# Rebudgeting of on-chip memory in the expert phase: one more slot in the weight ring, with the gather and output row buffers cut to one each

A Trainium2 kernel in Tile, reviewed for correctness before it was run.

## The reference

~~~python
import jax, jax.numpy as jnp
from jax import lax
import numpy as np
D_MODEL = 1024
BATCH = 1
SEQ = 512
DEPTH = 1
D_MIX = D_MODEL
CONV_W = D_MIX // 4
LRU_W = (D_MIX - CONV_W) // 2
GLA_V = D_MIX - CONV_W - LRU_W
CONV_K = 31
LRU_CONV_K = 4
LRU_BLOCKS = 6
LRU_BW = LRU_W // LRU_BLOCKS
LRU_C = 8.0
GLA_HEADS = 4
GLA_DV = GLA_V // GLA_HEADS
GLA_DK = GLA_DV // 2
GLA_RANK = 16
GLA_TAU = 16.0
GLA_CHUNK = 64
IN_WIDTH = 2 * CONV_W + 2 * LRU_W + 2 * GLA_HEADS * GLA_DK + GLA_V + GLA_RANK + GLA_V
N_GROUPS = 4
EXPERTS_PER_GROUP = 4
TOP_K = 2
D_EXPERT = D_MODEL // 2
EPS = 1e-6
kernel_name = "hybrid_conv_rglru_gla_hmoe_adaln"
def rms_norm(x, g):
    xf = x.astype(jnp.float32)
    y = xf * lax.rsqrt(jnp.mean(xf * xf, axis=-1, keepdims=True) + EPS)
    return (y * g.astype(jnp.float32)).astype(x.dtype)
def layer_norm(x, g, b):
    xf = x.astype(jnp.float32)
    mu = jnp.mean(xf, axis=-1, keepdims=True)
    var = jnp.mean(jnp.square(xf - mu), axis=-1, keepdims=True)
    y = (xf - mu) * lax.rsqrt(var + EPS)
    return (y * g.astype(jnp.float32) + b.astype(jnp.float32)).astype(x.dtype)
def causal_dw_conv(x, w, b):
    k = w.shape[0]
    y = lax.conv_general_dilated(
        x, w[:, None, :].astype(x.dtype), window_strides=(1,), padding=((k - 1, 0),),
        dimension_numbers=("NWC", "WIO", "NWC"), feature_group_count=x.shape[-1])
    return y + b
def rg_lru(xb, w_a, b_a, w_i, b_i, lam):
    bsz, s, w = xb.shape
    xh = xb.reshape(bsz, s, LRU_BLOCKS, LRU_BW)
    r = jax.nn.sigmoid(jnp.einsum("bshi,hij->bshj", xh, w_a).reshape(bsz, s, w) + b_a)
    i = jax.nn.sigmoid(jnp.einsum("bshi,hij->bshj", xh, w_i).reshape(bsz, s, w) + b_i)
    log_a = -LRU_C * r.astype(jnp.float32) * jax.nn.softplus(-lam.astype(jnp.float32))
    a = jnp.exp(log_a)
    mult = jnp.sqrt(-jnp.expm1(2.0 * log_a))
    u = mult * (i * xb).astype(jnp.float32)
    def combine(left, right):
        a1, b1 = left
        a2, b2 = right
        return a1 * a2, a2 * b1 + b2
    _, h = lax.associative_scan(combine, (a, u), axis=1)
    return h.astype(xb.dtype)
def gla_chunked(q, k, v, lg):
    bsz, s, h, dk = q.shape
    n = s // GLA_CHUNK
    def chunk(t):
        return t.reshape(bsz, n, GLA_CHUNK, h, t.shape[-1]).transpose(0, 3, 1, 2, 4)
    q, k, v, lg = chunk(q) * (dk ** -0.5), chunk(k), chunk(v), chunk(lg)
    b = lax.cumsum(lg, axis=3)
    b_last = b[:, :, :, -1:, :]
    q_in = q * jnp.exp(b)
    k_in = k * jnp.exp(-b)
    mask = jnp.tril(jnp.ones((GLA_CHUNK, GLA_CHUNK), dtype=bool))
    scores = jnp.where(mask, jnp.einsum("bhncd,bhnjd->bhncj", q_in, k_in), 0.0)
    o_intra = jnp.einsum("bhncj,bhnje->bhnce", scores, v)
    kv = jnp.einsum("bhncd,bhnce->bhnde", k * jnp.exp(b_last - b), v)
    decay = jnp.exp(b_last[:, :, :, 0, :])
    def step(state, inp):
        d, kvn = inp
        return d[..., None] * state + kvn, state
    s0 = jnp.zeros((bsz, h, dk, v.shape[-1]), jnp.float32)
    _, s_prev = lax.scan(step, s0, (decay.transpose(2, 0, 1, 3), kv.transpose(2, 0, 1, 3, 4)))
    s_prev = s_prev.transpose(1, 2, 0, 3, 4)
    o = o_intra + jnp.einsum("bhncd,bhnde->bhnce", q_in, s_prev)
    return o.transpose(0, 2, 3, 1, 4).reshape(bsz, s, h, v.shape[-1])
def token_mix(h, w_in, conv_dw_w, conv_dw_b, conv_ln_g, conv_ln_b, lru_conv_w, lru_conv_b,
              lru_w_a, lru_b_a, lru_w_i, lru_b_i, lru_lam, gla_w_gate, gla_b_gate, gla_norm_g, w_out):
    bsz, s, _ = h.shape
    sizes = [CONV_W, CONV_W, LRU_W, LRU_W, GLA_HEADS * GLA_DK, GLA_HEADS * GLA_DK, GLA_V, GLA_RANK, GLA_V]
    z = h @ w_in
    cv_v, cv_g, lr_x, lr_y, q, k, v, g_lr, og = jnp.split(z, np.cumsum(sizes)[:-1].tolist(), axis=-1)
    u = cv_v * jax.nn.sigmoid(cv_g)
    u = causal_dw_conv(u, conv_dw_w, conv_dw_b)
    u = jax.nn.silu(layer_norm(u, conv_ln_g, conv_ln_b))
    r = rg_lru(causal_dw_conv(lr_x, lru_conv_w, lru_conv_b), lru_w_a, lru_b_a, lru_w_i, lru_b_i, lru_lam)
    r = r * jax.nn.gelu(lr_y)
    lg = jax.nn.log_sigmoid((g_lr @ gla_w_gate + gla_b_gate).astype(jnp.float32)) / GLA_TAU
    o = gla_chunked(q.reshape(bsz, s, GLA_HEADS, GLA_DK).astype(jnp.float32),
                    k.reshape(bsz, s, GLA_HEADS, GLA_DK).astype(jnp.float32),
                    v.reshape(bsz, s, GLA_HEADS, GLA_DV).astype(jnp.float32),
                    lg.reshape(bsz, s, GLA_HEADS, GLA_DK))
    o = rms_norm(o, gla_norm_g.reshape(GLA_HEADS, GLA_DV)).reshape(bsz, s, GLA_V).astype(h.dtype)
    o = o * jax.nn.silu(og)
    mixed = jnp.concatenate([u, r, o], axis=-1)
    return mixed @ w_out
def hier_moe(h, w_rg, b_rg, w_re, b_re, w_gate, w_up, w_down):
    hf = h.astype(jnp.float32)
    g_logits = hf @ w_rg.astype(jnp.float32) + b_rg.astype(jnp.float32)
    p_g = jax.nn.softmax(g_logits, axis=-1)
    g_star = jnp.argmax(g_logits, axis=-1)
    p_sel = jnp.take_along_axis(p_g, g_star[..., None], axis=-1)
    e_all = jnp.einsum("bsd,gde->bsge", hf, w_re.astype(jnp.float32)) + b_re.astype(jnp.float32)
    e_logits = jnp.take_along_axis(e_all, g_star[..., None, None], axis=2)[:, :, 0]
    top_v, top_i = lax.top_k(e_logits, TOP_K)
    top_w = jax.nn.softmax(top_v, axis=-1) * p_sel
    w_in_group = jnp.sum(jax.nn.one_hot(top_i, EXPERTS_PER_GROUP) * top_w[..., None], axis=-2)
    comb = (jax.nn.one_hot(g_star, N_GROUPS)[..., None] * w_in_group[..., None, :]).astype(h.dtype)
    y = jnp.zeros_like(h)
    for g in range(N_GROUPS):
        a = jnp.einsum("bsd,edf->bsef", h, w_gate[g])
        up = jnp.einsum("bsd,edf->bsef", h, w_up[g])
        hid = jax.nn.silu(a) * up * comb[:, :, g, :, None]
        y = y + jnp.einsum("bsef,efd->bsd", hid, w_down[g])
    return y
def setup_inputs(seed: int = 0) -> dict:
    key = jax.random.key(seed)
    ks = jax.random.split(key, 32)
    f32 = jnp.float32
    def nrm(k, shape, scale):
        return jax.random.normal(k, shape, f32) * scale
    L = DEPTH
    a0 = jax.random.uniform(ks[14], (L, LRU_W), f32, 0.9, 0.999)
    return {
        "x": nrm(ks[0], (BATCH, SEQ, D_MODEL), 1.0),
        "c": nrm(ks[1], (BATCH, D_MODEL), 1.0),
        "w_ada": nrm(ks[2], (L, D_MODEL, 6 * D_MODEL), 0.5 * D_MODEL ** -0.5),
        "b_ada": nrm(ks[3], (L, 6 * D_MODEL), 0.02),
        "g_mix": 1.0 + nrm(ks[4], (L, D_MODEL), 0.02),
        "w_in": nrm(ks[5], (L, D_MODEL, IN_WIDTH), D_MODEL ** -0.5),
        "conv_dw_w": nrm(ks[6], (L, CONV_K, CONV_W), CONV_K ** -0.5),
        "conv_dw_b": nrm(ks[7], (L, CONV_W), 0.02),
        "conv_ln_g": 1.0 + nrm(ks[8], (L, CONV_W), 0.02),
        "conv_ln_b": nrm(ks[9], (L, CONV_W), 0.02),
        "lru_conv_w": nrm(ks[10], (L, LRU_CONV_K, LRU_W), LRU_CONV_K ** -0.5),
        "lru_conv_b": nrm(ks[11], (L, LRU_W), 0.02),
        "lru_w_a": nrm(ks[12], (L, LRU_BLOCKS, LRU_BW, LRU_BW), LRU_BW ** -0.5),
        "lru_b_a": nrm(ks[13], (L, LRU_W), 0.02),
        "lru_w_i": nrm(ks[15], (L, LRU_BLOCKS, LRU_BW, LRU_BW), LRU_BW ** -0.5),
        "lru_b_i": nrm(ks[16], (L, LRU_W), 0.02),
        "lru_lam": jnp.log(a0) - jnp.log1p(-a0),
        "gla_w_gate": nrm(ks[17], (L, GLA_RANK, GLA_HEADS * GLA_DK), GLA_RANK ** -0.5),
        "gla_b_gate": nrm(ks[18], (L, GLA_HEADS * GLA_DK), 0.02),
        "gla_norm_g": 1.0 + nrm(ks[19], (L, GLA_V), 0.02),
        "w_out": nrm(ks[20], (L, D_MIX, D_MODEL), D_MIX ** -0.5),
        "g_ffn": 1.0 + nrm(ks[21], (L, D_MODEL), 0.02),
        "w_route_group": nrm(ks[22], (L, D_MODEL, N_GROUPS), D_MODEL ** -0.5),
        "b_route_group": nrm(ks[23], (L, N_GROUPS), 0.01),
        "w_route_expert": nrm(ks[24], (L, N_GROUPS, D_MODEL, EXPERTS_PER_GROUP), D_MODEL ** -0.5),
        "b_route_expert": nrm(ks[25], (L, N_GROUPS, EXPERTS_PER_GROUP), 0.01),
        "w_gate": nrm(ks[26], (L, N_GROUPS, EXPERTS_PER_GROUP, D_MODEL, D_EXPERT), D_MODEL ** -0.5),
        "w_up": nrm(ks[27], (L, N_GROUPS, EXPERTS_PER_GROUP, D_MODEL, D_EXPERT), D_MODEL ** -0.5),
        "w_down": nrm(ks[28], (L, N_GROUPS, EXPERTS_PER_GROUP, D_EXPERT, D_MODEL), D_EXPERT ** -0.5),
        "g_final": 1.0 + nrm(ks[29], (D_MODEL,), 0.02),
    }
def reference(x, c, w_ada, b_ada, g_mix, w_in, conv_dw_w, conv_dw_b, conv_ln_g, conv_ln_b,
              lru_conv_w, lru_conv_b, lru_w_a, lru_b_a, lru_w_i, lru_b_i, lru_lam,
              gla_w_gate, gla_b_gate, gla_norm_g, w_out, g_ffn, w_route_group, b_route_group,
              w_route_expert, b_route_expert, w_gate, w_up, w_down, g_final):
    c_act = jax.nn.silu(c)
    for l in range(DEPTH):
        mod = (c_act @ w_ada[l] + b_ada[l])[:, None, :]
        sh1, sc1, gt1, sh2, sc2, gt2 = jnp.split(mod, 6, axis=-1)
        h = rms_norm(x, g_mix[l]) * (1.0 + sc1) + sh1
        x = x + gt1 * token_mix(h, w_in[l], conv_dw_w[l], conv_dw_b[l], conv_ln_g[l], conv_ln_b[l],
                                lru_conv_w[l], lru_conv_b[l], lru_w_a[l], lru_b_a[l], lru_w_i[l],
                                lru_b_i[l], lru_lam[l], gla_w_gate[l], gla_b_gate[l], gla_norm_g[l],
                                w_out[l])
        h = rms_norm(x, g_ffn[l]) * (1.0 + sc2) + sh2
        x = x + gt2 * hier_moe(h, w_route_group[l], b_route_group[l], w_route_expert[l],
                               b_route_expert[l], w_gate[l], w_up[l], w_down[l])
    return rms_norm(x, g_final)
_drawn_inputs = setup_inputs
def setup_inputs(seed=0):
    import zlib
    import numpy as np
    out = dict(_drawn_inputs(seed))
    spreads = {}
    factors = {'b_ada': 2.698,
     'g_mix': 7.327,
     'conv_dw_b': 28.235,
     'conv_ln_g': 21.769,
     'conv_ln_b': 22.101,
     'lru_conv_b': 7.647,
     'lru_b_a': 8.0,
     'lru_b_i': 8.0,
     'gla_b_gate': 8.0,
     'gla_norm_g': 8.0,
     'g_ffn': 5.965,
     'b_route_group': 8.0,
     'b_route_expert': 8.0,
     'g_final': 8.977}
    for name, (base, spread) in spreads.items():
        noise = np.random.default_rng([zlib.crc32(name.encode()), seed]).standard_normal(out[name].shape)
        drawn = base * np.exp(spread * noise) if base else spread * noise
        out[name] = __import__('jax').numpy.asarray(drawn.astype(out[name].dtype))
    for name, factor in factors.items():
        out[name] = (out[name] * factor).astype(out[name].dtype)
    return out
~~~

## The kernel before

This version passed the check below.

Parts that the change does not touch are left out, as marked.

~~~python
from contextlib import ExitStack
import concourse.bass as bass
import concourse.tile as tile
from concourse import mybir
from concourse.masks import make_identity
from concourse._compat import with_exitstack
F32 = mybir.dt.float32
F32R = mybir.dt.float32r
BF16 = mybir.dt.bfloat16
U32 = mybir.dt.uint32
AF = mybir.ActivationFunctionType
ALU = mybir.AluOpType
AX = mybir.AxisListType
PSUM = bass.MemoryType.PSUM
P = 128
D = 1024
T = 512
NT = T // P
KD = D // P
NE = 16
DE = 512
KE = DE // P
EPS = 1e-6
CHUNK = 64
NCH = T // CHUNK
NH = 4
DK = 48
DV = 96
TAU = 16.0
CONV_K = 31
PADIDX = 4096.0
AHEAD = 3
NS = 3
NB = 5
ND = NE - NS
HALF = P // 2
HELD = 15
EARLY = 12
LAST = [(0, 0), (0, 1), (1, 0), (1, 1), (2, 0), (3, 0), (2, 1), (3, 1)]
# ... lines 40 to 47 left out
):
# ... lines 49 to 57 left out
    h2_dram = nc.dram_tensor("h2_rows", (T, D), F32, kind="Internal").ap()
    xo_dram = nc.dram_tensor("xo_rows", (T, D), F32, kind="Internal").ap()
    mod_dram = nc.dram_tensor("mod_rows", (4, D), F32, kind="Internal").ap()
    const = ctx.enter_context(tc.tile_pool(name="const", bufs=1))
    psum = ctx.enter_context(tc.tile_pool(name="psum", bufs=1, space=PSUM))
    def pbank(tag, bufs, name):
        return psum.tile([P, 512], F32, tag=tag, bufs=bufs, name=name)
# ... lines 65 to 76 left out
    ident = const.tile([P, P], F32, name="ident")
    make_identity(nc, ident)
    ones = const.tile([P, P], F32, name="ones")
    nc.vector.memset(ones, 1.0)
    mhalf = const.tile([P, 4], F32, name="mhalf")
    nc.vector.memset(mhalf, -0.5)
    posm = const.tile([P, NT, NE], F32, name="posm")
    wtab = const.tile([P, NT, NE, 3], BF16, name="wtab")
    ptab = const.tile([P, NT, 2], BF16, name="ptab")
    iota1 = const.tile([P, P], F32, name="iota1")
    neg = const.tile([P, 4], F32, name="neg")
    utri = const.tile([P, P], BF16, name="utri")
    onesb = const.tile([P, P], BF16, name="onesb")
    sidx = const.tile([P, NE], U32, name="sidx")
    swt = const.tile([P, NE], F32, name="swt")
    ltok = const.tile([P, 2], F32, name="ltok")
    cntmax = const.tile([1, 1], mybir.dt.int32, name="cntmax")
    limit = const.tile([1, 2], F32, name="limit")
# ... lines 95 to 99 left out
    def onehot(pool, po, name):
        oh = pool.tile([P, NT, P], BF16, tag="ohs", name=f"ohs{name}")
# ... lines 102 to 104 left out
    def slot_rows(hots, si, name):
# ... lines 106 to 111 left out
        return nc.vector.tensor_scalar(si, ptb[:, 0:len(hots)], PADIDX, None, ALU.add)
    def slot_weights(hots, tabs, sw, name):
        pwt = small(f"pwt{name}")
        for j, (oh, ta) in enumerate(zip(hots, tabs)):
# ... lines 116 to 128 left out
    def add_ring(n, name, side="right"):
        pool = ctx.enter_context(tc.tile_pool(name=name, bufs=n, side=side, reuse_waits="tile"))
        rings.extend([pool] * n)
        return pool
    front = fs.enter_context(tc.tile_pool(name="front", bufs=1))
    wrp = gs.enter_context(tc.tile_pool(name="wrp", bufs=4, side="right"))
    hp = gs.enter_context(tc.tile_pool(name="hp", bufs=1, side="right"))
    early = es.enter_context(tc.tile_pool(name="early", bufs=1, side="right"))
    cs = early.tile([P, KD], F32, name="cs")
    nc.sync.dma_start(cs, c[0].rearrange("(p k) -> p k", k=KD))
    gmr = hp.tile([3 * KD, P], F32, name="gmr")
    xin = []
    for i in range(NT):
        t = early.tile([P, D], F32, name=f"xin{i}", tag="xin", bufs=4)
# ... lines 143 to 146 left out
    zeros = hp.tile([P, NH * 16], F32, name="zeros")
    nc.vector.memset(zeros, 0.0)
    hth = hp.tile([P, KD, T], F32R, name="hth")
    htl = hp.tile([P, KD, T], F32R, name="htl")
    vt = hp.tile([P, P], F32, name="vt")
    a1 = hp.tile([P, KD], F32, name="a1")
    sh1 = hp.tile([P, KD], F32, name="sh1")
    ca32 = hp.tile([P, KD, 32], F32, name="ca32")
    ca = early.tile([P, KD], F32, name="ca")
# ... lines 156 to 158 left out
    xT = early.tile([P, KD, T], F32, name="xT")
    ss = early.tile([P, NT], F32, name="ss")
    rs = early.tile([P, NT], F32, name="rs")
# ... lines 162 to 166 left out
    def ada_load(c0, n):
        wa = early.tile([P, KD, 2, n], F32, tag=f"wa{n}", bufs=3 if n == P else 2, name=f"wa{c0}")
# ... lines 169 to 173 left out
    def ada_first(c0, n, wa, others=()):
# ... lines 175 to 179 left out
        sa = early.tile([P, 256], F32, tag="sa", bufs=2, name=f"sa{c0}")
# ... lines 181 to 186 left out
        sb = early.tile([P, 2, 4], F32, tag="sb", bufs=2, name=f"sb{c0}")[:, 0:m, :]
# ... lines 188 to 197 left out
    def h_chunks(c0, n):
        for k in range(c0 // P, (c0 + n) // P):
            hf = early.tile([P, T], F32, tag="hf", bufs=2, name=f"hf{k}")
# ... lines 201 to 204 left out
    for i in range(NT):
        junk = early.tile([P, D], BF16, tag="junk", bufs=1, name=f"junk{i}")
# ... lines 207 to 209 left out
        if i == NT - 1:
            pv = small("pv")
            nc.tensor.transpose(pv[:, :3 * KD], gmr, ident[:3 * KD, :3 * KD])
            gcol = hp.tile([P, 3, KD], F32, name="gcol")
# ... lines 214 to 244 left out
    def steps(name, cols, n, units=(), ntap=0, padded=False):
        raws_ = {}
        def parts(kd):
            if kd % 2 == 0:
                raws_[kd // 2] = wrp.tile([P, 2, 384], F32, tag="wr", bufs=3, name=f"raw_{name}{kd}")
                load_cols(raws_[kd // 2], w_in, kd // 2, cols)
            raw = raws_[kd // 2]
            hi = wrp.tile([P, 384], F32R, tag="wh", name=f"hi_{name}{kd}")
            lo = wrp.tile([P, 384], F32R, tag="wl", name=f"lo_{name}{kd}")
# ... lines 254 to 282 left out
    def load_first(kk):
        rc = early.tile([P, 2, 512], F32, tag="rc", bufs=3, name=f"rc{kk}")
        load_cols(rc, w_in, kk, [(0, 512)])
        rq = early.tile([P, 2, 208], F32, tag="rq", bufs=3, name=f"rq{kk}")
# ... lines 287 to 298 left out
    def split_first(kk):
        rc, rq = firsts[kk]
        for k in range(2):
            kd = kk * 2 + k
            hi = early.tile([P, 512], F32R, tag="ch", bufs=4, name=f"hi_cv{kd}")
            lo = early.tile([P, 512], F32R, tag="cl", bufs=4, name=f"lo_cv{kd}")
            hq = early.tile([P, 256], F32R, tag="qh", bufs=4, name=f"hi_q{kd}")
            lq = early.tile([P, 256], F32R, tag="ql", bufs=4, name=f"lo_q{kd}")
# ... lines 307 to 337 left out
    vecs = hp.tile([P, P], F32, name="vecs")
    nc.vector.memset(vecs, 0.0)
    R_CW, R_CB, R_LG, R_LB = 0, 62, 64, 66
    R_LCW, R_LCB, R_BA, R_BI, R_LAM, R_GB = 68, 80, 83, 86, 89, 92
# ... lines 342 to 354 left out
    gbn = hp.tile([P, 2], F32, name="gbn")
    nc.vector.tensor_scalar(gbn, vt[:, R_GB:R_GB + 2], -1.0, None, ALU.mult)
    wgp = hp.tile([P, 2 * P], F32, name="wgp")
# ... lines 358 to 361 left out
    gnb = hp.tile([P, NH * DV], F32, name="gnb")
    bda = hp.tile([P, 3, P], F32, name="bda")
    bdi = hp.tile([P, 3, P], F32, name="bdi")
# ... lines 365 to 372 left out
    io = early.tile([P, 256], mybir.dt.int32, tag="sa", bufs=2, name="io")[:, 0:P]
    with tc.issue_after(normed.ins):
        nc.gpsimd.iota(io, pattern=[[1, P]], base=1, channel_multiplier=0)
        nc.gpsimd.tensor_copy(iota1, io)
        pio = early.tile([P, 1], mybir.dt.int32, name="pio")
        nc.gpsimd.iota(pio, pattern=[[0, 1]], base=0, channel_multiplier=1)
        tio = early.tile([P, NT], mybir.dt.int32, name="tio")
# ... lines 380 to 389 left out
    mid = gs.enter_context(tc.tile_pool(name="mid", bufs=1, side="right", reuse_waits="tile"))
    tmp = gs.enter_context(tc.tile_pool(name="tmp", bufs=2, side="right", reuse_waits="tile"))
    gla = ls_.enter_context(tc.tile_pool(name="gla", bufs=1, side="right", reuse_waits="tile"))
    wbp = ls_.enter_context(tc.tile_pool(name="wbp", bufs=2, side="right", reuse_waits="tile"))
    def t512(name, tag="t", bufs=8):
        return tmp.tile([P, T], F32, tag=tag, bufs=bufs, name=name)
    pab = {}
    def ada_second(j, k):
# ... lines 398 to 400 left out
        wa = wbp.tile([P, 2048], F32, tag="wb", name=f"wb{j}{k}")
# ... lines 402 to 405 left out
        if k == KD - 1:
            sa = wbp.tile([P, 512], F32, tag="wb", name=f"sab{j}")
# ... lines 408 to 418 left out
    upad = mid.tile([P, 2, CONV_K - 1 + T], F32, name="upad")
    nc.vector.memset(upad[:, :, 0:CONV_K - 1], 0.0)
    cacc = mid.tile([P, 2, T], F32, name="cacc")
# ... lines 422 to 435 left out
    scanm = gla.tile([P, T], F32, name="scanm")
    nc.gpsimd.memset(scanm, 1.0)
    nc.gpsimd.memset(scanm.rearrange("p (n c) -> p n c", c=CHUNK)[:, :, 0:1], 0.0)
    at = [gla.tile([P, T], F32, name=f"at{h}") for h in range(NH)]
    bt = [gla.tile([P, NCH, DV], F32, name=f"bt{h}") for h in range(NH)]
    kdt = [[gla.tile([P, NT, P], F32, name=f"kdt{p}{o}") for o in range(2)] for p in range(2)]
    dec = [gla.tile([P, NCH], F32, name=f"dec{p}") for p in range(2)]
    nb = [gla.tile([P, T], F32, name=f"nb{p}") for p in range(2)]
    df = [gla.tile([P, T], F32, name=f"df{p}") for p in range(2)]
    vs = gla.tile([P, NT, NH * DV], F32, name="vs")
    cmask = gla.tile([P, CHUNK], U32, name="cmask")
    cm32 = gla.tile([P, CHUNK], F32, name="cm32")
# ... lines 448 to 453 left out
    cl = mid.tile([P, 3], F32, name="cl")
    ncl = mid.tile([P, 3], F32, name="ncl")
    lam = vt[:, R_LAM:R_LAM + 3]
    sp = [mid.tile([P, 3], F32, name=f"sp{i}") for i in range(4)]
# ... lines 458 to 513 left out
    xps, xb = [], [gla.tile([P, T], F32, name=f"xb{i}") for i in range(3)]
    ra = [gla.tile([P, T], F32, name=f"ra{i}") for i in range(3)]
    th = [gla.tile([P, T], F32, name=f"th{i}") for i in range(3)]
    hl = [mid.tile([P, T], F32, name=f"hl{i}") for i in range(3)]
    for i in range(3):
        xp = gla.tile([P, 3 + T], F32, name=f"xp{i}")
# ... lines 520 to 605 left out
    def load_out(half, n):
        t = ring0[half].tile([P, 4, 512], F32, tag="raw", name=f"raw_o{half}{n}")
# ... lines 608 to 613 left out
    on = mid.tile([P, NT, NH * DV], F32, name="on")
    nc.sync.dma_start(gnb, gla_norm_g[0].rearrange("(o g) -> o g", o=1).broadcast_to((P, NH * DV)))
    def gla_out(i):
# ... lines 617 to 623 left out
        oss = tmp.tile([P, NH], F32, tag="oss", name=f"oss{i}")
# ... lines 625 to 645 left out
    modp = ctx.enter_context(tc.tile_pool(name="modp", bufs=3, reuse_waits="tile"))
    ring0.append(add_ring(2, "ring0b", side="left"))
    add_ring(1, "ring0c", side="left")
    mix = lts.enter_context(tc.tile_pool(name="mix", bufs=1, reuse_waits="tile"))
    mth = mix.tile([P, KD, T], F32R, name="mth")
    mtl = mix.tile([P, KD, T], F32R, name="mtl")
# ... lines 652 to 656 left out
    def row_tile(name):
        return modp.tile([P, D], F32, tag="row", name=name)
    def bcast(dst, row):
        nc.sync.dma_start(dst, row.rearrange("(o n) -> o n", o=1).broadcast_to((P, D)))
    wr = front.tile([P, KD, 32], F32, name="wr")
    nc.gpsimd.memset(wr, 0.0)
    br = front.tile([1, 20], F32, name="br")
    gt1, a2, sh2 = (row_tile(n) for n in ("gt1", "a2", "sh2"))
    sh2r = front.tile([KD, P], F32, name="sh2r")
    sh2c = front.tile([P, KD], F32, name="sh2c")
    lgc = front.tile([P, 20], F32, name="lgc")
# ... lines 668 to 683 left out
    def mod_logits():
        psh = small("psh")
        nc.tensor.transpose(psh[:, 0:KD], sh2r, ident[:KD, :KD])
        nc.vector.tensor_copy(sh2c, psh[:, 0:KD])
        plc = small("plc")
# ... lines 689 to 694 left out
    o256 = mid.tile([P, P], F32, name="o256")
    nc.gpsimd.memset(o256, 1.0 / 256.0)
    crs = mid.tile([P, NT], F32, name="crs")
# ... lines 698 to 706 left out
    def ln_var():
# ... lines 708 to 715 left out
        for i in range(NT):
            nc.vector.tensor_scalar_mul(dg[:, i * P:(i + 1) * P], ident, crs[:, i:i + 1])
        ln["r"] = small("plr")
        nc.tensor.matmul(ln["r"], ones, dg, start=True, stop=True)
# ... lines 720 to 731 left out
    for i in range(NT):
        sog = tmp.tile([P, NH * DV], F32, tag="sog", bufs=2, name=f"sog{i}")
        act(sog, pz[i][:, :NH * DV], AF.Silu)
        nc.vector.tensor_tensor(on[:, i, :], on[:, i, :], sog, ALU.mult)
    def og_out(i):
        pt = small(f"pot{i}")
        for cch in range(3):
            nc.tensor.transpose(pt[:, cch * P:(cch + 1) * P], on[:, i, cch * P:(cch + 1) * P], ident)
        split(mth[:, 5:8, i * P:(i + 1) * P], mtl[:, 5:8, i * P:(i + 1) * P],
              pt[:, :3 * P].rearrange("p (k t) -> p k t", k=3))
    wop = lts.enter_context(tc.tile_pool(name="wop", bufs=3, reuse_waits="tile"))
    ksteps = [kk * 2 + k for kk in order for k in range(2)]
    def w_left():
        for kd in ksteps:
            hi = wop.tile([P, 512], F32R, tag="wh", name=f"hi_o{kd}")
            lo = wop.tile([P, 512], F32R, tag="wl", name=f"lo_o{kd}")
# ... lines 748 to 750 left out
    def w_right():
        for n, kd in enumerate(ksteps):
            if kd not in right:
                if n < 6:
                    if n % 2 == 0:
                        both_ = ring0[n // 4].tile([P, 2, 2, 512], F32R, tag="raw", name=f"parts_o{kd}")
                    hi, lo = both_[:, n % 2, 0, :], both_[:, n % 2, 1, :]
                else:
                    hi = wop.tile([P, 512], F32R, tag="wh", name=f"hi_r{kd}")
                    lo = wop.tile([P, 512], F32R, tag="wl", name=f"lo_r{kd}")
# ... lines 761 to 772 left out
    late = lts.enter_context(tc.tile_pool(name="late", bufs=1, reuse_waits="tile"))
    xt = [late.tile([P, D], F32, name=f"xt{i}") for i in range(NT)]
    for i in range(NT):
        nc.sync.dma_start(xt[i], x[i * P:(i + 1) * P, :])
    mod_logits()
    add_ring(4, "ring1")
    add_ring(4, "ring1b")
    rings[:] = rings[4:] + [rings[n] for n in (2, 0, 1, 3)]
    NU = NS + NB + (ND - NB) // 2
    def alone(u):
# ... lines 783 to 786 left out
    chunks = []
    for u in range(NU + 1):
        for w, n, k in ((w_gate, u, KD), (w_up, u, KD), (w_down, u - 1, KE)):
            if 0 <= n < NU:
                chunks.extend((w, c, k, s, n, f"{'gud'[(w_gate, w_up, w_down).index(w)]}{c}{s}")
                              for s in range(2) for c in cols_of(n))
    picked = {}
    raws = {}
    nring = len(rings) + 4
    loads = []
    def after(d, other):
        tc.add_manual_dep(d.ins, other.ins.name, mybir.DependencyInfo(
            mybir.DependencyClass.Sync, mybir.DependencyReason.DATA), reason="few at a time")
    def load_chunk(i, *first):
        if i >= len(chunks):
            return
        w, c, k, s, _, name = chunks[i]
        raw = rings[i % nring].tile([P, k // 2, 4096 // k], F32, tag="raw", name=f"raw_{name}")
# ... lines 805 to 808 left out
        d = nc.sync.dma_start(raw, src.rearrange("e (p k) n -> p (e k) n", p=P)[:, s * (k // 2):(s + 1) * (k // 2), :])
        if len(loads) >= AHEAD:
            after(d, loads[-AHEAD])
        for other in first:
            after(d, other)
        loads.append(d)
        raws[i] = raw
    for i in range(nring - 8):
        load_chunk(i)
    def yres(i, half, ps):
        t = late.tile([P, 512], F32, tag="yr", bufs=1, name=f"yr{half}{i}")
# ... lines 820 to 822 left out
    sel = late.tile([P, 20], F32, name="sel")
    nc.vector.tensor_tensor(sel, ident[:, 0:20], ident[:, 32:52], ALU.add)
    nc.vector.tensor_tensor(sel, sel, ident[:, 64:84], ALU.add)
    nc.vector.tensor_tensor(sel, sel, ident[:, 96:116], ALU.add)
    lg = front.tile([P, NT, 20], F32, name="lg")
    ss2 = late.tile([P, NT], F32, name="ss2")
    xas = [late.tile([P, D], F32, name=f"xa{i}") for i in range(NT)]
    pls = {}
    def route_half(i, hf):
        xa = xas[i]
        cols = slice(hf * 512, hf * 512 + 512)
        nc.vector.tensor_tensor(xa[:, cols], xt[i][:, cols], a2[:, cols], ALU.mult)
        pt = big(f"ph2{i}{hf}")
        for kk in range(4):
            k = hf * 4 + kk
            nc.tensor.transpose(pt[:, kk * P:(kk + 1) * P], xa[:, k * P:(k + 1) * P], ident)
        h2t = late.tile([P, 4, P], F32, tag="h2t", bufs=2, name=f"h2t_{i}{hf}")
        nc.scalar.copy(h2t, pt.rearrange("p (k t) -> p k t", k=4))
        pl = small(f"pl{i}{hf}")
        for q in range(4):
            nc.tensor.matmul(pl[32 * q:32 * q + 32, 0:P], wr[:, hf * 4 + q, :], h2t[:, q, :], start=True, stop=True)
        pls[i, hf] = late.tile([P, P], F32, tag=f"pls{hf}", bufs=1 if hf else NT, name=f"pls{i}{hf}")
        nc.scalar.copy(pls[i, hf], pl[:, 0:P])
    def project(tiles, units=()):
        py = {i: big(f"py1{i}") for i in tiles}
        units, held = list(units), []
        for n, step in enumerate(w_right()):
            held.append(step)
            if KD - 3 <= n < KD - 1:
                continue
# ... lines 853 to 860 left out
    def route(i):
        route_half(i, 1)
        nc.sync.dma_start(xo_dram[i * P:(i + 1) * P, :], xt[i])
        junk = late.tile([P, D], BF16, tag="junk2", bufs=1, name=f"junk2{i}")
# ... lines 865 to 870 left out
    def rows(i):
# ... lines 872 to 874 left out
        else:
            nc.scalar.mul(xa, xa, ss2[:, i:i + 1])
            nc.gpsimd.tensor_tensor(xa, xa, sh2, ALU.add)
        nc.sync.dma_start(h2_dram[i * P:(i + 1) * P, :], xa)
    for i in range(NT):
        yres(i, 0, ps0[i])
    py = project((0, 1))
    for i in range(2):
        yres(i, 1, py[i])
    py = project((2, 3), [lambda i=i: [route_half(n, 0) for n in (i, i + 1)] for i in (0, 2)]
                 + [lambda i=i: route(i) for i in (0, 1)])
    for i in range(nring - 8, EARLY):
        load_chunk(i)
    for i in (0, 1):
        rows(i)
# ... lines 890 to 892 left out
    for i in range(2, NT):
        rows(i)
    keep_busy(10)
    gat = [row_tile(f"gat{i}") for i in range(2)]
    gt2 = row_tile("gt2")
    for g in gat:
        nc.gpsimd.memset(g, 0.0)
    lts.close()
    add_ring(4, "ring2", side="left")
    mw = ctx.enter_context(tc.tile_pool(name="mw", bufs=3, reuse_waits="tile"))
    hpool = ctx.enter_context(tc.tile_pool(name="hot", bufs=4, reuse_waits="tile"))
    shalf = hpool.tile([P, 2 * (NU - NS - NB)], U32, bufs=1, name="shalf")
    nc.gpsimd.memset(shalf, int(PADIDX))
    cw = hpool.tile([P, NT, NE], F32, bufs=1, name="cw")
    pos = hpool.tile([P, NT, NE], F32, bufs=1, name="pos")
    cnt = hpool.tile([P, NE], F32, bufs=1, name="cnt")
    ranked = hpool.tile([1, ND], mybir.dt.int32, bufs=1, name="ranked")
    rts = ctx.enter_context(ExitStack())
    def scatter(y, si):
        nc.gpsimd.indirect_dma_start(out=xo_dram, out_offset=bass.IndirectOffsetOnAxis(ap=si, axis=0),
                                     in_=y, in_offset=None, bounds_check=T - 1, oob_is_err=False,
                                     compute_op=ALU.add)
    rt = rts.enter_context(tc.tile_pool(name="rt", bufs=1, side="right", reuse_waits="tile"))
    def r_(shape, name, dt=F32):
        return rt.tile(shape, dt, name=name)
    def first_max(vals, mx, name):
        shape = list(vals.shape)
        dims = len(shape) - 1
        def wide(t):
            return t.unsqueeze(dims).broadcast_to(shape)
# ... lines 923 to 953 left out
    nc.vector.scalar_tensor_tensor(posm, pp[:, 0:NT * NE].rearrange("p (i e) -> p i e", e=NE), 1.0, chob,
                                   ALU.add, ALU.mult)
    def gather(e):
        g = gat[e % 2]
        return g, nc.gpsimd.indirect_dma_start(out=g, out_offset=None, in_=h2_dram,
                                     in_offset=bass.IndirectOffsetOnAxis(ap=sidx[:, e:e + 1], axis=0),
                                               bounds_check=T - 1, oob_is_err=False)
    hots, placed, gathers = [], [], []
    for e in range(2):
        hots.append(onehot(hpool, posm[:, :, e], f"{e}"))
        placed.append(slot_rows(hots[e:], sidx[:, e:e + 1], f"{e}"))
        gathers.append(gather(e))
    pc = small("pcnt")
    for i in range(NT):
        nc.tensor.matmul(pc[:, 0:NE], onesb, chob[:, i, :], start=(i == 0), stop=(i == NT - 1))
    nc.vector.tensor_copy(cnt, pc[:, 0:NE])
    much = r_([1, ND], "much")
    nc.vector.tensor_scalar(much, cnt[0:1, NS:], float(HALF), None, ALU.is_gt)
    over = r_([1, 2], "over")
# ... lines 973 to 977 left out
    counted = nc.vector.tensor_scalar(cntmax, cmx, 0.0, None, ALU.max)
    wide_ = (P, ND, ND)
    rank = hpool.tile([P, ND], F32, bufs=1, name="rank")
    which = hpool.tile([P, ND, ND], F32, bufs=1, name="which")
    def rank_experts():
        key = r_([P, ND], "key")
        nc.vector.scalar_tensor_tensor(key, cnt[:, NS:], float(P), iota1[:, 0:ND], ALU.mult, ALU.add)
        nc.vector.tensor_tensor(which, key[:, None, :].broadcast_to(wide_), key[:, :, None].broadcast_to(wide_),
                                ALU.is_gt)
        nc.vector.tensor_reduce(rank, which, axis=AX.X, op=ALU.add)
        nc.vector.tensor_tensor(which, rank[:, None, :].broadcast_to(wide_),
                                iota1[:, 0:ND, None].broadcast_to(wide_), ALU.subtract)
        nc.vector.tensor_scalar(which, which, -1.0, None, ALU.is_equal)
        named = r_([1, ND, ND], "named")
        nc.vector.tensor_tensor(named, which[0:1], iota1[0:1, None, NS - 1:NE - 1].broadcast_to((1, ND, ND)),
                                ALU.mult)
        with nc.allow_low_precision("whole numbers under 16"):
# ... lines 995 to 1024 left out
    def unit_onehot(u):
# ... lines 1026 to 1029 left out
        oh = hpool.tile([P, NT, P], BF16, tag="ohs", name=f"ohs{u}")
# ... lines 1031 to 1035 left out
    def unit_weights(u, oh):
        cs_ = cols_of(u)
        pwt = small(f"pwt{u}")
        n = P // len(cs_)
        for a, c in enumerate(cs_):
            rows_ = slice(a * n, a * n + n)
# ... lines 1042 to 1047 left out
    def unit_slots(u, oh):
        slot_rows([oh], sidx[:, u:u + 1], f"{u}")
        if not alone(u) and u < NU - 2:
            for a, half in enumerate(halves_of(u)):
                rows_ = slice(a * HALF, a * HALF + HALF)
# ... lines 1053 to 1057 left out
    unit_slots(2, unit_onehot(2))
    for i in range(EARLY, HELD):
        load_chunk(i)
    load_chunk(HELD, gathers[0][1])
    splits = {}
    def full(u):
        return u % 4 == 3
    def split_quarter(i, s):
# ... lines 1066 to 1068 left out
        raw = raws[i]
        if s and k == KE and half and not full(u):
            return raw[:, 1:2, :], None
        hi = mw.tile([P, k // 4, 4096 // k], F32R, tag="mh", name=f"mh_{name}{s}")
        lo = mw.tile([P, k // 4, 4096 // k], F32R, tag="ml", name=f"ml_{name}{s}")
        split(hi, lo, raw[:, s * (k // 4):(s + 1) * (k // 4), :])
        if s:
            load_chunk(i + nring)
        return hi, lo
    keep_busy(4)
# ... lines 1079 to 1083 left out
    with tc.If(many > 0):
        bcast(gt2, mod_dram[3])
        with tc.tile_pool(name="ov", bufs=1) as ov:
            room = ov.tile([P, NE], F32, name="ov_room")
# ... lines 1088 to 1091 left out
            with tc.For_i(0, NE, 1) as e:
                pe_ = ov.tile([P, NT], F32, name="ov_pos")
                te = ov.tile([P, NT, 1, 3], BF16, name="ov_tab")
                we = ov.tile([P, NT, 1], F32, name="ov_we")
# ... lines 1096 to 1098 left out
                def weights(w, k, s, name):
                    t = ov.tile([P, k // 2, 4096 // k], F32, tag="ov_w", name=name)
# ... lines 1101 to 1103 left out
                with tc.For_i(0, NT, 1):
                    si = ov.tile([P, 1], U32, tag="ov_si", name="ov_si")
                    sw = ov.tile([P, 1], F32, tag="ov_sw", name="ov_sw")
                    hot = [onehot(ov, pe_, f"ov")]
                    slot_rows(hot, si, f"ov")
                    slot_weights(hot, [te[:, :, 0, :]], sw, f"ov")
                    g = ov.tile([P, D], F32, tag="ov_g", name="ov_g")
                    nc.vector.memset(g, 0.0)
                    nc.gpsimd.indirect_dma_start(out=g, out_offset=None, in_=h2_dram,
                                                 in_offset=bass.IndirectOffsetOnAxis(ap=si, axis=0),
                                                 bounds_check=T - 1, oob_is_err=False)
                    gx = ov.tile([P, KD, P], F32, tag="ov_x", name="ov_x")
                    for hf in range(2):
                        pt = small(f"ov_pt{hf}")
                        for kk in range(4):
                            k = hf * 4 + kk
                            nc.tensor.transpose(pt[:, kk * P:(kk + 1) * P], g[:, k * P:(k + 1) * P], ident)
                        nc.vector.tensor_copy(gx[:, hf * 4:hf * 4 + 4, :], pt.rearrange("p (k t) -> p k t", k=4))
                    pa, pu = big("ov_pa"), big("ov_pu")
                    for ps, w in ((pa, w_gate), (pu, w_up)):
                        for s in range(2):
                            wt = weights(w, KD, s, "ov_w")
                            for kk in range(KD // 2):
                                k = s * (KD // 2) + kk
                                nc.tensor.matmul(ps, gx[:, k, :], wt[:, kk, :], start=(k == 0), stop=(k == KD - 1))
                    sa = ov.tile([P, DE], F32, tag="ov_sa", name="ov_sa")
                    nc.scalar.activation(sa, pa, AF.Silu)
                    hid = ov.tile([P, KE, P], F32, tag="ov_hid", name="ov_hid")
                    nc.vector.scalar_tensor_tensor(hid.rearrange("s k p -> s (k p)"), pu, sw, sa, ALU.mult, ALU.mult)
                    pt = small("ov_ph")
                    for k in range(KE):
                        nc.tensor.transpose(pt[:, k * P:(k + 1) * P], hid[:, k, :], ident)
                    ht = ov.tile([P, KE, P], F32, tag="ov_ht", name="ov_ht")
                    nc.vector.tensor_copy(ht, pt.rearrange("p (k t) -> p k t", k=KE))
                    y = ov.tile([P, D], F32, tag="ov_g", name="ov_y")
                    ps = [big(f"ov_pd{hf}") for hf in range(2)]
                    for s in range(2):
                        wd_ = weights(w_down, KE, s, "ov_wd")
                        for kk in range(KE // 2):
                            k = s * (KE // 2) + kk
                            for hf in range(2):
                                nc.tensor.matmul(ps[hf], ht[:, k, :], wd_[:, kk, hf * 512:(hf + 1) * 512],
                                                 start=(k == 0), stop=(k == KE - 1))
                    for hf in range(2):
                        cols = slice(hf * 512, hf * 512 + 512)
# ... lines 1149 to 1151 left out
    with ExitStack() as ms:
        me = ms.enter_context(tc.tile_pool(name="me", bufs=2, reuse_waits="tile"))
# ... lines 1154 to 1160 left out
        def xtrans(u, g):
            xh = me.tile([P, KD, P], F32R if alone(u) else F32, tag="xh", bufs=1, name=f"xh{u}")
            xl = me.tile([P, KD, P], F32R, tag="xl", bufs=1, name=f"xl{u}") if alone(u) else None
            gv = g.rearrange("t (p k) -> t p k", k=KD)
            for hf in range(2):
                pt = small(f"pgt{u}{hf}")
                for kk in range(4):
                    k = hf * 4 + kk
                    nc.tensor.transpose(pt[:, kk * P:(kk + 1) * P], gv[:, :, k], ident)
                pt = pt.rearrange("p (k t) -> p k t", k=4)
                ks = slice(hf * 4, hf * 4 + 4)
                if alone(u):
                    turned_ = split(xh[:, ks, :], xl[:, ks, :], pt)
                else:
                    (nc.vector.tensor_copy if hf else nc.scalar.copy)(xh[:, ks, :], pt)
            return xh, xl, turned_ if alone(u) else None
        def rows_of(a):
            return slice(a * HALF, a * HALF + HALF)
        def spent(n):
            for _ in range(n):
                load_chunk(used[0] + nring)
                used[0] += 1
        def proj(u, ps, xs):
            xh, xl, _ = xs
            if alone(u):
                for s, (hi, lo) in enumerate(quarters()):
# ... lines 1187 to 1197 left out
        def hid_t(u, hid):
            pt = small(f"pht{u}")
            hv = hid.rearrange("s (p k) -> s p k", k=KE)
            for k in range(KE):
                nc.tensor.transpose(pt[:, k * P:(k + 1) * P], hv[:, :, k], ident)
            pt = pt.rearrange("p (k t) -> p k t", k=KE)
            if not alone(u):
                ht = me.tile([P, KE, P], F32, tag="hh", bufs=2, name=f"ht{u}")
                nc.scalar.copy(ht, pt)
                return None, None, ht
            n = KE if full(u) else KE - 1
            hh = me.tile([P, KE, P], F32R, tag="hh", bufs=2, name=f"hh{u}")[:, 0:n, :]
            hlo = me.tile([P, KE, P], F32R, tag="hlo", bufs=1, name=f"hlo{u}")[:, 0:n, :]
            nc.scalar.copy(hh, pt[:, 0:n, :])
            nc.vector.tensor_tensor(hlo, pt[:, 0:n, :], hh.bitcast(F32), ALU.subtract)
            if full(u):
                return hh, hlo, None
            ht = me.tile([P, P], F32, tag="ht", bufs=1, name=f"ht{u}")
            nc.scalar.copy(ht, pt[:, KE - 1, :])
            return hh, hlo, ht
        def down(u, hs):
# ... lines 1219 to 1222 left out
            if alone(u):
                for k, (hi, lo) in enumerate(quarters()):
                    for hf in range(2):
                        if lo is None:
                            nc.tensor.matmul(ps[hf], ht, hi[:, 0, cols(hf)], start=False, stop=True)
                        else:
                            mm3(ps[hf], hh[:, k, :], hlo[:, k, :], hi[:, 0, cols(hf)], lo[:, 0, cols(hf)],
                                k == 0, k == KE - 1)
                    yield ps
                return
            def both(k, hf):
                for a in range(2):
                    nc.tensor.matmul(ps[hf][rows_of(a)], ht[:, k, rows_of(a)],
                                     raws[used[0] + k // 2 * 2 + a][:, k % 2, cols(hf)],
                                     start=(k == 0), stop=(k == KE - 1))
            if u == NU - 1:
                for k, hf in LAST:
                    both(k, hf)
                    yield ps[hf]
                return
            for k in range(KE):
                for hf in range(2):
                    both(k, hf)
                yield ps
            spent(4)
        def whole(u, hs):
            *_, ps = down(u, hs)
            if alone(u) and not full(u):
                load_chunk(used[0] - 1 + nring)
            y = scaled(u, ps)
            for si in ((sidx[:, u:u + 1],) if alone(u) else halves_of(u)):
                scatter(y, si)
        def scaled(u, ps):
            y = me.tile([P, D], F32, tag="ye", bufs=2, name=f"ye{u}")
            for hf in range(2):
                cols = slice(hf * 512, hf * 512 + 512)
                nc.vector.tensor_tensor(y[:, cols], ps[hf], gt2[:, cols], ALU.mult)
            return y
        warm = me.tile([P, 1], F32, tag="s3", name="warm")
        warmed = nc.scalar.activation(warm, ones[:, 0:1], AF.Silu)
        def in_order(dst, src, name):
            dims = (P, NT, ND, ND)
            t = me.tile([P, D], F32, tag="ye", bufs=2, name=name)[:, 0:NT * ND * ND]
            t = t.rearrange("p (i r e) -> p i r e", i=NT, r=ND)
            nc.vector.tensor_tensor(t, src[:, :, NS:].unsqueeze(2).broadcast_to(dims),
                                    which[:, None, :, :].broadcast_to(dims), ALU.mult)
            nc.vector.tensor_reduce(dst, t, axis=AX.X, op=ALU.add)
        def ordered():
            in_order(pos[:, :, 0:ND], posm, "posr")
            cwr = me.tile([P, NT, ND], F32, tag="cwr", bufs=1, name="cwr")
            in_order(cwr, cw, "cwrt")
            in_three(wtab[:, :, NS:, :], cwr, cwr)
        for i in range(HELD + 1, nring):
            load_chunk(i)
        bcast(gt2, mod_dram[3])
        xs = xtrans(0, gat[0])
        prev = None
        for u in range(NU):
            if u + 2 < NU:
                gather(u + 2)
            pa = big(f"pga{u}")
            proj(u, pa, xs)
            if u == 0:
                with tc.issue_after(xs[2].ins):
                    ordered()
            if u + 3 < NU:
                hot = unit_onehot(u + 3)
            if prev is not None:
                hs = hid_t(u - 1, prev)
            pu = big(f"pup{u}")
            proj(u, pu, xs)
            if u + 3 < NU:
                unit_slots(u + 3, hot)
            if u + 1 < NU:
                xs = xtrans(u + 1, gat[(u + 1) % 2])
            if u == NU - 1:
                rows14 = down(u - 1, hs)
                next(rows14)
            elif prev is not None:
                whole(u - 1, hs)
            sa = me.tile([P, DE], F32, tag="sact", bufs=1, name=f"sact{u}")
            nc.scalar.activation(sa, pa, AF.Silu)
            nc.vector.scalar_tensor_tensor(sa, pu, swt[:, u:u + 1], sa, ALU.mult, ALU.mult)
            prev = sa
        free = [len(chunks)]
        def slot(dt, name):
            free[0] += 1
            return rings[(free[0] - 1) % nring].tile([P, 2, D], dt, tag="raw", name=name)
        nc.vector.tensor_copy(ltok, sidx[:, NU - 2:NU])
        def onehot_back(e, dt, tag):
            oh = me.tile([P, T], dt, tag=tag, bufs=1, name=f"oht{e}")
            for i in range(NT):
                nc.vector.tensor_scalar(oh[:, i * P:(i + 1) * P], iota1, float(i * P - 1),
                                        ltok[:, e - NU + 2:e - NU + 3], ALU.add, ALU.is_equal)
            return oh
        oh14 = onehot_back(NU - 2, F32R, "xl")
        oh15 = onehot_back(NU - 1, F32R, "xh")
        next(rows14)
        hs = hid_t(NU - 1, prev)
        *_, pd = rows14
        y14 = scaled(NU - 2, pd)
        def in_parts(name):
            return slot(F32R, name)
# ... lines 1326 to 1332 left out
        for i in range(NT):
            xo.append(slot(F32, f"xo{i}"))
            nc.sync.dma_start(xo[i][:, 0, :], xo_dram[i * P:(i + 1) * P, :])
        gfin = slot(F32, "gfin")[:, 0, :]
# ... lines 1337 to 1341 left out
            for n in range(2):
                nc.tensor.matmul(pf[i, hf], oh[:, i * P:(i + 1) * P], t[:, n, hf * 512:hf * 512 + 512],
                                 start=(start and n == 0), stop=(not start and n == 1))
        y15 = me.tile([P, D], F32, tag="ye", bufs=2, name="ye15")
        sq = me.tile([P, NT, 2], F32, tag="s3", name="sq")
        rn = me.tile([P, NT], F32, tag="rn", bufs=1, name="rn")
        def half15(hf, ps):
            cols = slice(hf * 512, hf * 512 + 512)
            nc.vector.tensor_tensor(y15[:, cols], ps, gt2[:, cols], ALU.mult)
            part(p15, y15, hf)
        def back_add(i, hf):
            back(i, hf, oh15, p15, False)
# ... lines 1354 to 1361 left out
        def finish(i):
            for cols in ((slice(0, 512), slice(512, D)) if i == NT - 1 else (slice(0, D),)):
                nc.vector.scalar_tensor_tensor(xo[i][:, 1, cols], xo[i][:, 0, cols], rn[:, i:i + 1], gfin[:, cols],
                                               ALU.mult, ALU.mult)
                nc.sync.dma_start(out[i * P:(i + 1) * P, cols], xo[i][:, 1, cols])
        for n, ps in enumerate(down(NU - 1, hs)):
            if n == 3:
                for i in range(NT):
# ... lines 1370 to 1385 left out
_INS = [
# ... lines 1387 to 1391 left out
_OUTS = [((1, 512, 1024), "float32")]
def kernel(**inputs):
# ... lines 1394 to 1400 left out
    for name in _INS:
        a = _np.ascontiguousarray(inputs[name])
        arrays[f"in_{name}_dram"] = a
        args.append(nc.dram_tensor(f"in_{name}_dram", a.shape, _mybir.dt.from_np(a.dtype), kind="ExternalInput").ap())
    for i, (shape, dtype) in enumerate(_OUTS):
        dt = _mybir.dt.from_np(_np.dtype(dtype))
        args.append(nc.dram_tensor(f"out_{i}_dram", shape, dt, kind="ExternalOutput").ap())
# ... lines 1408 to 1412 left out
~~~

## The change

The change deepens the weight prefetch ring from 17 to 18 chunks of 8 KiB, so that one more expert weight block can be in flight. The space comes from keeping one gather buffer `gat` instead of two, and from a single row tile `yrow` that replaces the two `ye` buffers and the overflow path's `ov_g`. The overflow path also writes its hidden product in place over `sa` instead of in `ov_hid`. Each gather now runs one unit ahead rather than two, after the transposes of the current unit have read `gat`.

~~~diff
--- before.py
+++ after.py
@@ -791,9 +791,9 @@
                 chunks.extend((w, c, k, s, n, f"{'gud'[(w_gate, w_up, w_down).index(w)]}{c}{s}")
                               for s in range(2) for c in cols_of(n))
     picked = {}
     raws = {}
-    nring = len(rings) + 4
+    nring = len(rings) + 5
     loads = []
     def after(d, other):
         tc.add_manual_dep(d.ins, other.ins.name, mybir.DependencyInfo(
             mybir.DependencyClass.Sync, mybir.DependencyReason.DATA), reason="few at a time")
@@ -812,9 +812,9 @@
         for other in first:
             after(d, other)
         loads.append(d)
         raws[i] = raw
-    for i in range(nring - 8):
+    for i in range(nring - 9):
         load_chunk(i)
     def yres(i, half, ps):
         t = late.tile([P, 512], F32, tag="yr", bufs=1, name=f"yr{half}{i}")
         cs_ = slice(half * 512, half * 512 + 512)
@@ -882,9 +882,9 @@
     for i in range(2):
         yres(i, 1, py[i])
     py = project((2, 3), [lambda i=i: [route_half(n, 0) for n in (i, i + 1)] for i in (0, 2)]
                  + [lambda i=i: route(i) for i in (0, 1)])
-    for i in range(nring - 8, EARLY):
+    for i in range(nring - 9, EARLY):
         load_chunk(i)
     for i in (0, 1):
         rows(i)
     for i in range(2, NT):
@@ -892,14 +892,14 @@
         route(i)
     for i in range(2, NT):
         rows(i)
     keep_busy(10)
-    gat = [row_tile(f"gat{i}") for i in range(2)]
+    gat = row_tile("gat")
     gt2 = row_tile("gt2")
-    for g in gat:
-        nc.gpsimd.memset(g, 0.0)
+    yrow = row_tile("yrow")
+    nc.gpsimd.memset(gat, 0.0)
     lts.close()
-    add_ring(4, "ring2", side="left")
+    add_ring(5, "ring2", side="left")
     mw = ctx.enter_context(tc.tile_pool(name="mw", bufs=3, reuse_waits="tile"))
     hpool = ctx.enter_context(tc.tile_pool(name="hot", bufs=4, reuse_waits="tile"))
     shalf = hpool.tile([P, 2 * (NU - NS - NB)], U32, bufs=1, name="shalf")
     nc.gpsimd.memset(shalf, int(PADIDX))
@@ -953,17 +953,17 @@
                              start=(j == 0), stop=(j == i))
     nc.vector.scalar_tensor_tensor(posm, pp[:, 0:NT * NE].rearrange("p (i e) -> p i e", e=NE), 1.0, chob,
                                    ALU.add, ALU.mult)
     def gather(e):
-        g = gat[e % 2]
-        return g, nc.gpsimd.indirect_dma_start(out=g, out_offset=None, in_=h2_dram,
+        return nc.gpsimd.indirect_dma_start(out=gat, out_offset=None, in_=h2_dram,
                                      in_offset=bass.IndirectOffsetOnAxis(ap=sidx[:, e:e + 1], axis=0),
                                                bounds_check=T - 1, oob_is_err=False)
     hots, placed, gathers = [], [], []
     for e in range(2):
         hots.append(onehot(hpool, posm[:, :, e], f"{e}"))
         placed.append(slot_rows(hots[e:], sidx[:, e:e + 1], f"{e}"))
-        gathers.append(gather(e))
+        if e == 0:
+            gathers.append(gather(e))
     pc = small("pcnt")
     for i in range(NT):
         nc.tensor.matmul(pc[:, 0:NE], onesb, chob[:, i, :], start=(i == 0), stop=(i == NT - 1))
     nc.vector.tensor_copy(cnt, pc[:, 0:NE])
@@ -1057,9 +1057,9 @@
         unit_weights(u, hots[u])
     unit_slots(2, unit_onehot(2))
     for i in range(EARLY, HELD):
         load_chunk(i)
-    load_chunk(HELD, gathers[0][1])
+    load_chunk(HELD, gathers[0])
     splits = {}
     def full(u):
         return u % 4 == 3
     def split_quarter(i, s):
@@ -1106,9 +1106,9 @@
                     sw = ov.tile([P, 1], F32, tag="ov_sw", name="ov_sw")
                     hot = [onehot(ov, pe_, f"ov")]
                     slot_rows(hot, si, f"ov")
                     slot_weights(hot, [te[:, :, 0, :]], sw, f"ov")
-                    g = ov.tile([P, D], F32, tag="ov_g", name="ov_g")
+                    g = yrow
                     nc.vector.memset(g, 0.0)
                     nc.gpsimd.indirect_dma_start(out=g, out_offset=None, in_=h2_dram,
                                                  in_offset=bass.IndirectOffsetOnAxis(ap=si, axis=0),
                                                  bounds_check=T - 1, oob_is_err=False)
@@ -1127,16 +1127,15 @@
                                 k = s * (KD // 2) + kk
                                 nc.tensor.matmul(ps, gx[:, k, :], wt[:, kk, :], start=(k == 0), stop=(k == KD - 1))
                     sa = ov.tile([P, DE], F32, tag="ov_sa", name="ov_sa")
                     nc.scalar.activation(sa, pa, AF.Silu)
-                    hid = ov.tile([P, KE, P], F32, tag="ov_hid", name="ov_hid")
-                    nc.vector.scalar_tensor_tensor(hid.rearrange("s k p -> s (k p)"), pu, sw, sa, ALU.mult, ALU.mult)
+                    nc.vector.scalar_tensor_tensor(sa, pu, sw, sa, ALU.mult, ALU.mult)
                     pt = small("ov_ph")
                     for k in range(KE):
-                        nc.tensor.transpose(pt[:, k * P:(k + 1) * P], hid[:, k, :], ident)
+                        nc.tensor.transpose(pt[:, k * P:(k + 1) * P], sa[:, k * P:(k + 1) * P], ident)
                     ht = ov.tile([P, KE, P], F32, tag="ov_ht", name="ov_ht")
                     nc.vector.tensor_copy(ht, pt.rearrange("p (k t) -> p k t", k=KE))
-                    y = ov.tile([P, D], F32, tag="ov_g", name="ov_y")
+                    y = yrow
                     ps = [big(f"ov_pd{hf}") for hf in range(2)]
                     for s in range(2):
                         wd_ = weights(w_down, KE, s, "ov_wd")
                         for kk in range(KE // 2):
@@ -1252,19 +1251,18 @@
             y = scaled(u, ps)
             for si in ((sidx[:, u:u + 1],) if alone(u) else halves_of(u)):
                 scatter(y, si)
         def scaled(u, ps):
-            y = me.tile([P, D], F32, tag="ye", bufs=2, name=f"ye{u}")
+            y = yrow
             for hf in range(2):
                 cols = slice(hf * 512, hf * 512 + 512)
                 nc.vector.tensor_tensor(y[:, cols], ps[hf], gt2[:, cols], ALU.mult)
             return y
         warm = me.tile([P, 1], F32, tag="s3", name="warm")
         warmed = nc.scalar.activation(warm, ones[:, 0:1], AF.Silu)
         def in_order(dst, src, name):
             dims = (P, NT, ND, ND)
-            t = me.tile([P, D], F32, tag="ye", bufs=2, name=name)[:, 0:NT * ND * ND]
-            t = t.rearrange("p (i r e) -> p i r e", i=NT, r=ND)
+            t = yrow[:, 0:NT * ND * ND].rearrange("p (i r e) -> p i r e", i=NT, r=ND)
             nc.vector.tensor_tensor(t, src[:, :, NS:].unsqueeze(2).broadcast_to(dims),
                                     which[:, None, :, :].broadcast_to(dims), ALU.mult)
             nc.vector.tensor_reduce(dst, t, axis=AX.X, op=ALU.add)
         def ordered():
@@ -1274,13 +1272,13 @@
             in_three(wtab[:, :, NS:, :], cwr, cwr)
         for i in range(HELD + 1, nring):
             load_chunk(i)
         bcast(gt2, mod_dram[3])
-        xs = xtrans(0, gat[0])
+        xs = xtrans(0, gat)
         prev = None
         for u in range(NU):
-            if u + 2 < NU:
-                gather(u + 2)
+            if u + 1 < NU:
+                gather(u + 1)
             pa = big(f"pga{u}")
             proj(u, pa, xs)
             if u == 0:
                 with tc.issue_after(xs[2].ins):
@@ -1293,9 +1291,9 @@
             proj(u, pu, xs)
             if u + 3 < NU:
                 unit_slots(u + 3, hot)
             if u + 1 < NU:
-                xs = xtrans(u + 1, gat[(u + 1) % 2])
+                xs = xtrans(u + 1, gat)
             if u == NU - 1:
                 rows14 = down(u - 1, hs)
                 next(rows14)
             elif prev is not None:
@@ -1341,9 +1339,9 @@
                 pf[i, hf] = (small if hf and i < 2 else big)(f"pf{i}{hf}")
             for n in range(2):
                 nc.tensor.matmul(pf[i, hf], oh[:, i * P:(i + 1) * P], t[:, n, hf * 512:hf * 512 + 512],
                                  start=(start and n == 0), stop=(not start and n == 1))
-        y15 = me.tile([P, D], F32, tag="ye", bufs=2, name="ye15")
+        y15 = yrow
         sq = me.tile([P, NT, 2], F32, tag="s3", name="sq")
         rn = me.tile([P, NT], F32, tag="rn", bufs=1, name="rn")
         def half15(hf, ps):
             cols = slice(hf * 512, hf * 512 + 512)
~~~

## The check

The check is the build for the chip, then a run in the instruction-level simulator with its race detector on. The run must end, and the outputs must be finite and agree with the reference within bounds. The ways it can end:

A. it passes
B. a data race: two accesses to the same memory (SBUF, PSUM or DRAM) that nothing orders, a PSUM bank conflict among them
C. a semaphore race: a wait that different increments can meet, or an increment or clear that is not ordered with a wait and can change what the wait sees
D. deadlock or hang: instructions wait on each other for ever, whether the build finds the cycle, the simulator stops, or the run times out
E. NaN or inf turns up in an output or on the way
F. wrong values: finite, but they differ from the reference by more than the check allows
G. a read of memory that was never written or still holds another tile's data, or an access out of bounds
H. the build refuses the kernel: no space, an operand or instruction that the hardware rules do not allow, or a check of the builder such as low-precision accumulation
I. the chip stops the program with an error

## The review, before the run

**Ring indices.** `EARLY = 12` loads happen before ring2 exists, so `rings` must hold at least 12 entries there; it holds 13. `nring` is then 18, and `nring - 9` is still 9. Loads run 0..8, 9..11, 12..14, 15 (`HELD`). `range(HELD + 1, nring)`, formerly chunk 16 alone, now also loads chunk 17 into the fifth ring2 slot. If the first quarter of chunk 0 is split earlier, it requests no load, since `split_quarter` calls `load_chunk` only for nonzero `s`. The `AHEAD` edges point only at loads already issued, so they form no cycle. Every later chunk n is requested when n-18 is spent, up to chunk 95.

**Tail slots.** There are 96 chunks and 96 % 18 = 6. The seven tail tiles (two sets of parts, four `xo`, `gfin`) therefore take positions 6..12. They displace chunks 78..84: the last of unit 9's down weights, unit 11's gate weights and part of its up weights. All of these are consumed before the tail. Each tile is 8 KiB, as before.

**`gat`.** `gather(u + 1)` comes after `xtrans(u, gat)` in program order, and `xtrans(u + 1, gat)` comes after the gather. Both hazards are on one tile, so they are tracked. `sidx` column u+1 is written two trips earlier, or before the loop for units 1 and 2. Rows skipped by the bounds check keep the previous unit's finite rows, where before they kept those of unit u-2. Padding slots carry weight zero. The initial memset covers unit 0.

**`gathers`.** The list now holds instructions, and `load_chunk(HELD, gathers[0])` matches. `gather(1)` moves to trip 0.

**`yrow` in the main loop.** `in_order` writes 4·13·13 = 676 columns, then reduces exactly those. The second call reuses the same bytes on the Vector engine, with tracked dependencies. `scaled` writes both 512-column halves before `scatter` reads the row, and the next unit's write waits for that scatter. In the tail, `y14` must be split into its parts before `half15` overwrites the row. The visible order supports this: `y14` is made before the parts are built, and `y15` is written only in the final `down` loop.

**`yrow` slot.** `modp` has three `row` slots, held by `gt1`, `a2` and `sh2`, and then by `gat`, `gt2` and `yrow`. The first write of `yrow` in the code is the memset inside `tc.If` and two `For_i` loops, and the tile lives on after them. `gt2` already had its first write inside the `If`. Tiles from PSUM pools opened outside are already first written inside these loops.

If the branch is not taken, the first real write is in `ordered()`, queued behind `xs[2]`. That split follows gather 0, which follows the `h2_dram` stores, which follow the last read of `sh2`. The old readers are therefore ordered even when the branch is skipped.

**Overflow path.** `g` and `y` already shared one `ov_g` slot, so using one tile is equivalent. The in-place `scalar_tensor_tensor(sa, pu, sw, sa, ...)` is the form the main loop uses. `sa[:, k * P:(k + 1) * P]` is the same slice as the old `hid[:, k, :]`.

**Space.** The ring adds 8192 bytes per partition.
- `me` loses two `ye` buffers, 8192 bytes, for a net change of zero.
- `ov` loses 4096 + 2048, for a net increase of 2048.
- From the visible tiles, `me` is now about 17.2 KB and `ov` about 17.6 KB; before they were about 25.4 KB and 23.8 KB. The peak thus grows by roughly 0.4 KB.
- Rings, `modp` 12 KiB, `mw` 24 KiB, the visible `const`, `front` and `hot` tiles near 10 KiB and `ov` come to about 200 KiB. The Trainium skill's SBUF page gives about 208 KiB usable on trn2.

This fits on the visible tiles, but left-out tiles could narrow the margin.

**Numerics and PSUM.** No matmul flag, bank or dtype changes. The arithmetic is the same.

The least trusted places are the first write of `yrow` inside nested dynamic loops and the space left for `ov`.

Chances: A 82%, B 4%, C 1%, D 4%, E 1%, F 2%, G 2%, H 4%, I 0%.

Forecast: A.

## The result

The version passed the check. It also gave the right result on a Trainium2 chip.

## Which parts matter

Each of these was run through the same check:

- the change without its part at lines 957 to 1061 (from `g = gat[e % 2]`) of the kernel before: was refused by the build ("AssertionError: indirect_dma_start: the index AP has 128 indices, but the out AP has 1024 partitions, and the two must be equal. The chip ignores the index AP's length: it uses one index per partition of the out AP, from partition 0 of the index tile onward. On trn2, extra indices went unused and missing ones came from the index tile's next partitions. Slice both APs to the same number of partitions. /   line 1407, in kernel: trunk_kernel(tc, *args) /   line 965, in trunk_kernel: gathers.append(gather(e))")
- the change without its part at lines 1256 to 1266 (from `y = me.tile([P, D], F32, tag="ye", bufs=2, name=f"ye{u}")`) of the kernel before: was refused by the build ("ValueError: Not enough space for pool "me" with 24.8125 kb per partition, max_allocated=0 in MemoryType.SB. There was 17.46875 kb per partition left /   Pool allocated at kernel.py:1152 /   line 1408, in kernel: trunk_kernel(tc, *args)")

## Why

Ring, gather buffer and output row changed together, and the sizes and the code order still agree.

**Space.** The fifth `ring2` slot costs 8 KiB per partition. It is paid for by dropping the two 4 KiB `ye` buffers, `me.tile([P, D], F32, tag="ye", bufs=2, ...)`.

The run that kept `ye` in `scaled` and `in_order` decides this. It was refused with "Not enough space for pool "me" with 24.8125 kb per partition" and "17.46875 kb per partition left". Without `ye`, `me` holds:
- `xh` 4096, `xl` 4096 and `hh` 4096 bytes;
- `hlo` 2048, `sact` 2048 and `ht` 512;
- `cwr` 224, `s3` 64 and `rn` 32, each padded to 32 bytes.

That is 16.8125 KiB, so 0.65625 KiB stays free. One `ye` buffer kept would have needed 4 KiB more.

**Overflow pool.** In `ov`, the four large tiles `ov_w`, `gx`, `sa` and `ht` and the 1 KiB one-hot tile make 17 KiB. If `ov` starts where `me` does, about 0.47 KiB remains for its small tiles, and the old 2 KiB `ov_hid` would not have fitted. That was not run.

**`modp`.** It has `bufs=3`. `gt1`, `a2` and `sh2` are followed by `gat`, `gt2` and `yrow`, three rows for three slots. `yrow` replaces the second gather buffer there, so this pool does not grow.

**`gat`.** The order is `xtrans(u, gat)`, then `gather(u + 1)`, then `xtrans(u + 1, gat)`. Tile tracks both hazards on the one tile. The index column is ready: trip u writes column u + 3 through `unit_slots`, and columns 1 and 2 are written before the loop.

With one buffer, a kept `gather(u + 2)` would have been ordered too, but unit 2's rows would have stood in for unit 1's, giving finite wrong values. An early gather of unit 1, without `if e == 0:`, would in the same way have put unit 1's rows in unit 0's place. Neither was run.

The run without the part at lines 957 to 1061 kept `g = gat[e % 2]` with `gat` a tile. The index then selects one row of 1024 elements, and the build refused it: "the out AP has 1024 partitions".

**`yrow`.** `in_order` uses 4·13·13 = 676 columns and reduces them before the next use. `scaled` writes the row and the scatters read it, so the next unit's write waits for them. The tail makes `y14` before `half15` writes `y15`. The lines that split `y14` are left out; a split placed after that write would have used the wrong row, and the passing run's outputs agreed with the reference.

**Ring.** `nring = len(rings) + 5` is 18, with 13 rings at that point. `nring - 9` keeps the first batch at 9 loads. `add_ring(5, ...)` fills positions 13 to 17. A kept `add_ring(4, ...)` would have left 17 entries, and `rings[i % nring]` would have failed at chunk 17. That was not run.

**Not settled.** Nothing shown says whether the inputs take the overflow branch, so `yrow` inside the dynamic loops and the in-place `sa` may have been built without being executed. No timing is shown either.

## On a chip

The result states that this version also gave the right result on a Trainium2 chip, so the path those inputs took is not left to the simulator alone. Whether the overflow branch ran there is not shown. For DMA ordering, the Trainium skill's page on DMA bandwidth and descriptors says that the ordering a kernel author has between a DMA and an earlier DMA whose bytes it reads is the completion semaphore, not a shared queue or engine; for `gat` and `yrow` the waits are those that Tile derives from the accesses to these tiles.

## The review in hindsight

The forecast was right. The deciding steps were the byte account, "The ring adds 8192 bytes per partition" against two `ye` buffers, and the count of three `row` slots for `gat`, `gt2` and `yrow`. Its figure of about 17.2 KB for `me` matches the 16.8125 KiB that follows from the build message.

One flaw is real. The total of "about 200 KiB" against about 208 suggests several KiB to spare, while the build message implies 0.65625 KiB for `me`. If `ov` starts where `me` does, the estimated growth of 0.4 KB at the peak therefore used up most of the slack. The review did say that left-out tiles could narrow the margin, and it ranked this place among the least trusted.

The ordering argument for `gat` was sound: it placed `gather(u + 1)` between two `xtrans` calls and checked when column u + 1 of `sidx` is written.

## What to carry to other kernels

When a prefetch ring grows by shrinking other buffers, add up bytes per partition for every pool that is live beside it; here the build refused the version that kept the 8 KiB of `ye` buffers. When two buffers become one, change every place that indexes the old list in the same edit, as the refused `gat[e % 2]` run shows. Also move the prefetch distance down with the buffer count, and check that each fill stands in the code after the last read of what it replaces.
